# A change to a kernel

A Trainium2 kernel in raw Bass. Each change is traced through the code before it is run; then its result is given, and at the end why.

## The inputs

From the reference program:

~~~python
D_MODEL = 1024
BATCH = 1
SEQ = 256
DEPTH = 2
CHUNK = 64
N_META = 16
Q_BLOCK = 128
PAD = Q_BLOCK - N_META
N_A_LAYERS = DEPTH // 2
N_B_LAYERS = DEPTH - N_A_LAYERS
RMS_EPS = 1e-6
GN_EPS = 1e-5
ROPE_THETA = 10000.0
MASK_VALUE = -1e30
RET_HEADS = 4
RET_QK_DIM = D_MODEL // RET_HEADS
RET_V_DIM = 2 * D_MODEL // RET_HEADS
RET_IN = 2 * RET_HEADS * RET_QK_DIM + 2 * RET_HEADS * RET_V_DIM
MLA_HEADS = 8
MLA_NOPE = 128
MLA_ROPE = 64
MLA_V = 128
MLA_Q_RANK = 768
MLA_KV_RANK = 512
FFN_HIDDEN = ((8 * D_MODEL + 3 * 256 - 1) // (3 * 256)) * 256
DEPTH_2 = 1
H_A = 8
HD_A = 64
W_A = H_A * HD_A
MOBA_BLOCK = 256
MOBA_TOPK = 3
Q_CHUNK = 64
NUM_BUCKETS = 32
MAX_EXACT = NUM_BUCKETS // 2
MAX_DISTANCE = 128
H_B = 4
HD_B = 128
W_B = H_B * HD_B
CONV_K = 4
DN_CHUNK = 64
N_GROUPS = 4
EXPERTS_PER_GROUP = 8
TOPK_IN_GROUP = 2
D_FF_EXPERT = 256
D_IN = 3 * W_A + 4 * W_B + 2 * H_B + 2 * D_MODEL
N_MOD = 6
EPS = 1e-6
NEG = -1e30
_drawn_inputs = setup_inputs
def setup_inputs(seed=0):
    out = dict(first_inputs(seed))
    for name, value in second_inputs(seed + 1).items():
        if name != "x":
            out[name + "_2"] = value
    return out
def setup_inputs(seed=0):
    import zlib
    import numpy as np
    out = dict(_drawn_inputs(seed))
    spreads = {}
    factors = {'norm_mix_g': 3.749,
     'norm_ffn_g': 4.391,
     'ret_gn_g': 8.0,
     'mla_norm_kv_g': 8.0,
     'mla_kv_a_norm_g': 8.0,
     'mla_q_a_norm_g': 8.0,
     'rel_bias_2': 3.152,
     'final_norm_w_2': 7.78,
     'norm1_w_2': 8.0,
     'norm2_w_2': 4.781,
     'b_mod_2': 3.458,
     'onorm_w_2': 8.0,
     'b_rg_2': 8.0,
     'b_re_2': 23.304}
    for name, (base, spread) in spreads.items():
        noise = np.random.default_rng([zlib.crc32(name.encode()), seed]).standard_normal(out[name].shape)
        drawn = base * np.exp(spread * noise) if base else spread * noise
        out[name] = jnp.asarray(drawn.astype(out[name].dtype))
    for name, factor in factors.items():
        out[name] = (out[name] * factor).astype(out[name].dtype)
    return out
~~~

## The kernel

This version passes the check below. Parts that the changes do not touch are left out, as marked.

~~~python
from contextlib import ExitStack
import numpy as np
import concourse.bass as bass
from concourse import mybir
F32 = mybir.dt.float32
F32R = mybir.dt.float32r
ALU = mybir.AluOpType
ACT = mybir.ActivationFunctionType
AX = mybir.AxisListType.X
P = 128
D = 1024
DT = D // P
META, SEQ = 16, 256
T0 = META + SEQ
TOK = [(0, META), (META, META + P), (META + P, T0)]
PAD = P - META
# ... lines 17 to 19 left out
RH, RDK, RDV = 4, 256, 512
MH, NOPE, ROPE = 8, 128, 64
QR, KVR = 768, 512
QT, KVT = QR // P, KVR // P
FF = 2816
FT = FF // P
AH, AHD = 8, 64
BH, BHD = 4, 128
CONV = 4
NG, EPG, EF = 4, 8, 256
NE = NG * EPG
BUCKETS = 32
# ... lines 32 to 40 stand in the diff
VEC = {}
_at = 0
for _name, _n in [("c", DT), ("b_mod", MODS * DT), ("mix0", DT), ("ffn0", DT), ("gn", 16), ("kv", DT), ("mix1", DT),
# ... lines 44 to 50 left out
_at = 0
SC_W = T0 + SEQ + P
# ... lines 53 to 60 stand in the diff
UNITS = (MODS * D * D + D * (2 * RH * RDK + 2 * RH * RDV) + RH * RDV * D + D * (KVR + P) + D * QR + KVR * MH * 256
         + QR * MH * (NOPE + ROPE) + D * D + 2 * 3 * D * FF
# ... lines 63 to 70 stand in the diff
EXPERTS_FIRST = UNITS - PAIRS * PAIR_UNITS
assert PAIR_UNITS == SLOTS
def constants():
    f = np.float32
    tab = np.zeros((P, NTAB), f)
    def put(name, a, rows=P):
        tab[:rows, TAB[name]:TAB[name] + a.shape[1]] = a
# ... lines 78 to 87 left out
    pos = np.arange(T0) + PAD
# ... lines 89 to 92 left out
        at = TAB["decay"] + h * SC_W
# ... lines 94 to 96 left out
    m = np.where(seen.T, 0.0, NEG)
    put("mask", np.concatenate([m[META:META + P, :META + P], m[META + P:, :]], axis=1))
# ... lines 99 to 105 stand in the diff
    put("half1", np.broadcast_to(i[:, None] >= CHUNK, (P, P)))
    lv = [((i[None, :] >> n) & 1 == 1) & ((i[:, None] >> n) == (i[None, :] >> n) - 1) for n in range(6)]
    put("level", np.concatenate(lv, axis=1))
# ... lines 109 to 111 left out
    b = np.where(n < 16, n, np.minimum(large, BUCKETS - 1))
    b = np.where(d < 0, BUCKETS, b)
# ... lines 114 to 119 stand in the diff
    k, f = w.shape
    b = w.reshape(k // P, P, f // P, P).transpose(2, 0, 1, 3).reshape(-1, UB, P, P)
    return b.transpose(0, 2, 1, 3).reshape(-1, P, UNIT)
def wide_units(w):
    k, f = w.shape
    b = w.reshape(k // P, P, f // 512, 512).transpose(2, 0, 1, 3).reshape(-1, UB // 4, P, 512)
    return b.transpose(0, 2, 1, 3).reshape(-1, P, UNIT)
def pair_units(a, b):
    k, f = a.shape
    both = np.stack([a.reshape(k, f // P, P), b.reshape(k, f // P, P)], axis=2)
    return narrow_units(both.reshape(k, 2 * f))
def weight_stream(i):
    r = i["ret_w_in"][0]
    qk = [r[:, base + h * RDK:base + (h + 1) * RDK] for h in range(RH) for base in (0, RH * RDK)]
    kva = i["mla_w_kv_a"]
# ... lines 135 to 148 stand in the diff
                                           axis=0).reshape(D, D)))
    out.append(narrow_units(i["w_out_2"][0]))
    gate, up = i["w_e_gate_2"][0].reshape(NE, D, EF), i["w_e_up_2"][0].reshape(NE, D, EF)
# ... lines 152 to 157 left out
    return np.concatenate(out, axis=0)
# ... lines 159 to 171 left out
    return np.concatenate(parts, axis=1)
def build(nc, weights, vectors_in, tables_in, tokens_in, rel_bias, skew, out):
    with ExitStack() as ctx:
        def sb(name, *shape):
            return ctx.enter_context(nc.sbuf_tensor(name, list(shape), F32))
        def sem(name):
            return ctx.enter_context(nc.semaphore(name))
        ring = sb("ring", P, SLOTS, UNIT)
        vec = sb("vec", P, NVEC)
        tab = sb("tab", P, NTAB)
        h = sb("h", P, DT, T0)
        sq = sb("sq", P, DT, T0)
# ... lines 184 to 189 stand in the diff
        eps_t = sb("eps_t", P, 4)
        zero_w = sb("zero_w", P, P)
        rt = sb("rt", P, 640)
        rounds_t = ctx.enter_context(nc.sbuf_tensor("rounds_t", [P, 1], mybir.dt.int32))
        with ExitStack() as twins:
            hn = twins.enter_context(nc.sbuf_tensor("hn", [P, DT, T0], F32))
            arena = twins.enter_context(nc.sbuf_tensor("arena", [P, 23400], F32))
        hn_lo = ctx.enter_context(nc.sbuf_tensor("hn_low", [P, DT, T0], F32R))
# ... lines 198 to 211 left out
        qk = carve(4 * RH, T0, at=0)
# ... lines 213 to 242 left out
        gates = carve(16, SEQ)
# ... lines 244 to 247 left out
        X = carve(NP, P)
# ... lines 249 to 268 left out
        bias_w = v_r.rearrange("p a b -> p (a b)")[0:AH, 0:512]
        o_a = carve(4, SEQ, at=delta_at)
        p_a = carve(2, MOBA_W)
# ... lines 272 to 278 stand in the diff
        e_act = carve(2, P)
        e_in = carve(DT, P)
# ... lines 281 to 304 left out
        bank = [ctx.enter_context(nc.psum_tensor(f"bank{n}", [P, 512], F32)) for n in range(8)]
        SLOT_W = SEQ
        def turned_act(k, n):
            return bank[1][:, SEQ + k * P:SEQ + (k + n) * P]
        def V(name, k=0, n=1):
# ... lines 310 to 321 stand in the diff
        made = {}
        def S(name):
            if name not in made:
                made[name] = sem(name)
            return made[name]
        def done(n):
            return n + 1
        def freed(n):
            return n // BANKS + 1
        def wait_stored(eng, n):
            eng.wait_ge(evacuated[n % BANKS], freed(n))
        at = {}
        n = 0
        for name, count in [("qk", 4 * RH)]:
# ... lines 336 to 338 left out
        n += 3 * RH
        for hh in range(RH):
# ... lines 341 to 352 stand in the diff
        norm_sq, norm_out = {}, {}
        a = b = 0
# ... lines 355 to 359 left out
        ALL = slice(0, T0)
        block = ctx.enter_context(nc.Block())
        @block.sync
# ... lines 363 to 368 stand in the diff
            with sp.Fori(1, rounds) as r:
                for s in range(SLOTS):
                    sp.wait_ge(unit_begun, (r - 1) * SLOTS + s + 2)
                    load(s, weights[bass.ds(r * SLOTS + s, 1)].rearrange("a p n -> (a p) n"))
            for u in range(rounds * SLOTS, UNITS):
                sp.wait_ge(unit_begun, u - SLOTS + 2)
                load(u % SLOTS, weights[u])
            sp.wait_ge(S("rounds_ready"), 1)
            more = sp.value_load(rounds_t[0:1, 0:1], min_val=1, max_val=SEQ // CAP)
            first = UNITS - PAIRS * SLOTS
            with sp.If(more > 1):
                with sp.Fori(1, more) as r:
                    with sp.Fori(0, PAIRS) as pair:
                        for s in range(SLOTS):
                            sp.wait_ge(unit_begun, (r * PAIRS + pair) * SLOTS + (first + s - SLOTS + 2))
# ... lines 384 to 390 left out
        def _(pool):
# ... lines 392 to 404 left out
            def low(layer, n, turn=None):
                count = layer * FFN_UNITS + n + 1
# ... lines 407 to 417 left out
        def _(pe):
            mm = nc.tensor.matmul
            pos = [0, 0]
            def weight(turn=None, per_turn=0):
                blk = pos[0]
                pos[0] += 1
                unit, place = divmod(blk, UB)
                slot = unit % SLOTS
# ... lines 426 to 445 left out
            def wide(K, stationary, tiles, ready=None):
# ... lines 447 to 451 left out
                for k in range(K):
                    if ready:
                        ready(k)
                    unit, half = divmod(pos[0] // 4, 2)
                    pos[0] += 4
                    slot = unit % SLOTS
                    if half == 0:
                        pe.wait_ge(slot_loaded[slot], 16 * (unit // SLOTS + 1))
                    for j, (lo, hi) in enumerate(tiles):
                        last = mm(bank[(t + j) % BANKS][0:hi - lo, :], stationary(k)[:, lo:hi],
                                  ring[:, slot, half * 512:(half + 1) * 512], start=k == 0, stop=k == K - 1)
                        if half == 0 and j == 0:
                            last.then_inc(unit_begun, 1)
                        if k == K - 1:
                            last.then_inc(tile_done, 1)
            def norm_sum(name, K, cols):
                for k in range(K):
                    pe.wait_ge(squared, norm_sq[name] + k + 1)
                    last = mm(bank[7][:, 0:cols], ones, sq[:, k, 0:cols], start=k == 0, stop=k == K - 1)
# ... lines 471 to 498 stand in the diff
                for d in range(4):
                    wait_stored(pe, at["av", hh] + d)
                    last = mm(bank[6][:, 0:T0], ones, o_r[:, 4 * hh + d, :], start=d == 0, stop=d == 3)
# ... lines 502 to 543 left out
            def split_tile(layer, first, K, high, low, cols, ready=None, turn=None):
# ... lines 545 to 549 left out
                for k in range(K):
# ... lines 551 to 555 left out
                    if place == 0:
                        count = layer * FFN_UNITS + n + 1
                        pe.wait_ge(S("w_lo_ready"), count if turn is None else turn * SLOTS + count)
                    cut = slice(place * P, (place + 1) * P)
                    wh, wl = w_hi[:, n % SPLITS, cut], w_lo[:, n % SPLITS, cut]
                    begun = mm(dst[:, 0:cols], wh, high(k), start=k == 0, stop=False)
                    if place == 0:
                        begun.then_inc(unit_begun, 1)
                    mm(dst[:, 0:cols], wh, low(k), start=False, stop=False)
                    last = mm(dst[:, 0:cols], wl, high(k), start=False, stop=k == K - 1)
# ... lines 566 to 571 stand in the diff
                assert pos[0] == first
                high, low = (lambda k: src(hn_hi, k)), (lambda k: src(hn_lo, k))
                for t in range(SLOTS):
                    split_tile(layer, first, DT, high, low, cols,
                               (lambda k: pe.wait_ge(S("hn_split"), layer * DT + k + 1)) if t == 0 else None)
# ... lines 577 to 582 left out
                for t in range(turns * SLOTS, 2 * FT):
                    split_tile(layer, first, DT, high, low, cols)
                for t in range(DT):
                    split_tile(layer, first, FT, lambda k: ff_hi[:, k, 0:cols], lambda k: ff_lo[:, k, 0:cols], cols,
# ... lines 587 to 592 stand in the diff
                narrow(DT, lambda k: hn[:, k, XC], SEQ, normed_ready("mix1", DT) if t == 0 else None)
            norm_sum("ckv", KVT, T0)
# ... lines 595 to 625 left out
            def values(tag, j, pv, v_cols, meta, rows, between):
# ... lines 627 to 632 left out
                if meta:
                    if j:
                        pe.wait_ge(S(tag + "_ptm"), j)
                    nc.tensor.transpose(bank[7][0:META, 0:P], pv[:, 0:META], ident)
# ... lines 637 to 642 stand in the diff
                dst = bank[t % BANKS]
                pe.wait_ge(S(tag + "_pt"), j + 1)
# ... lines 645 to 648 left out
                last = mm(dst[rows, P:SEQ], v[:, o + 1, v_cols], pt[:, 0, SEQ:3 * P], start=False, stop=not meta,
                          skip_group_check=True)
                if meta:
                    pe.wait_ge(S(tag + "_ptm"), j + 1)
                    last = mm(dst[rows, 0:SEQ], v[0:META, 0, v_cols], pt_meta[0:META, 0, :], start=False, stop=True,
                              skip_group_check=True)
                last.then_inc(tile_done, 1)
            def mla_values(j, between):
                if j == 0:
                    wait_stored(pe, at["vm"] + 5)
                values("mla", j, p_m[:, j % 2, :], slice(j * P, (j + 1) * P), True, slice(0, P), between)
# ... lines 660 to 668 stand in the diff
            for tt in range(2):
                for k in range(DT):
# ... lines 671 to 861 left out
            def scatter(g):
                pe.wait_ge(S("out_split"), g * 2 + 2)
                pe.wait_ge(S("sel_t_stored"), g)
                for t in range(DT):
                    cut = slice((t % 4) * P, (t % 4 + 1) * P)
                    dst = bank[4 + t // 2][:, (t % 2) * SEQ:(t % 2 + 1) * SEQ]
                    mm(dst, out_hi[:, t // 4, cut], sel_t[:, 0, :], start=False, stop=False, skip_group_check=True)
                    last = mm(dst, out_lo[:, t // 4, cut], sel_t[:, 0, :], start=False, stop=t % 2 == 1,
                              skip_group_check=True)
# ... lines 871 to 915 left out
            pe.wait_ge(S("moe_added"), DT)
            norm_sum("final2", DT, SEQ)
# ... lines 918 to 930 stand in the diff
                    fn(sq[:, k, 0:cols], src(k), ACT.Square).then_inc(squared, 1)
                act.wait_ge(summed, norm_no[name] + 1)
                if norm_no[name]:
                    act.wait_ge(normed, norm_out[norm_k[norm_no[name] - 1][0]] + 1)
# ... lines 935 to 949 stand in the diff
                for j, (lo, hi) in enumerate(TOK):
                    src, free = take()
                    fn(v_r[0:hi - lo, j, g * RDV:(g + 1) * RDV], src[0:hi - lo, :], ACT.Copy).then_inc(free, 1)
            def gn_root(hh):
                act.wait_ge(S("gn_var"), hh + 1)
                fn(rms[:, :], bank[7][:, 0:T0], ACT.Sqrt, bias=eps_col(GN_EPS), scale=1.0 / RDV).then_inc(S("gn_root"), 1)
# ... lines 956 to 958 left out
            for hh in range(RH):
# ... lines 960 to 966 left out
                for d in range(4):
                    src, free = take()
                    fn(o_r[:, 4 * hh + d, :], src[:, 0:T0], ACT.Copy).then_inc(free, 1)
            gn_square(RH - 1)
            gn_root(RH - 1)
            def high(layer, n, turn=None):
                more = lambda v, per: v if turn is None else turn * per + v
                u = FFN_FIRST[layer] + n
                act.wait_ge(slot_loaded[u % SLOTS], more(16 * (u // SLOTS + 1), 16))
                if n >= SPLITS:
                    act.wait_ge(unit_begun, more(u - SPLITS + 2, SLOTS))
                fn(w_hi[:, n % SPLITS, :], ring[:, u % SLOTS, :], ACT.Copy).then_inc(S("w_hi_ready"), 1)
# ... lines 979 to 988 stand in the diff
                    fn(x(hn_hi), x(hn), ACT.Copy).then_inc(S("hn_hi_ready"), 1)
                turns = 2 * FT // SLOTS
                def gate(pair, turn=None):
                    t = first_tile + 2 * pair
                    more = lambda n, per: n if turn is None else turn * per + n
                    act.wait_ge(tile_done, more(done(t), SLOTS))
                    act.wait_ge(S("ff_split"), more(layer * FT + pair + 1, SLOTS // 2))
                    fn(ff_gate[:, pair % 2, 0:cols], bank[t % BANKS][:, 0:cols], ACT.Silu).then_inc(evacuated[t % BANKS], 1)
# ... lines 997 to 1003 left out
            def with_high(layer, first):
# ... lines 1005 to 1010 left out
                    wait_stored(act, first + k)
# ... lines 1012 to 1017 stand in the diff
                fn(ckv[:, t, :], src[:, 0:T0], ACT.Copy).then_inc(free, 1)
            tile[0] = at["qa"]
            for t in range(QT):
                src, free = take()
                fn(cq[:, t, :], src[:, 0:SEQ], ACT.Copy).then_inc(free, 1)
            norm("ckv", lambda k: ckv[:, k, :], KVT, T0, KVR, lambda k: wait_stored(act, at["kva"] + k))
            norm("cq", lambda k: cq[:, k, :], QT, SEQ, QR, lambda k: wait_stored(act, at["qa"] + k))
            for t in range(MH):
                src, free = take()
                fn(k_m[:, t, :], src[:, 0:T0], ACT.Copy).then_inc(free, 1)
            for g in range(2):
                for j, (lo, hi) in enumerate(TOK):
                    src, free = take()
                    fn(v_m[0:hi - lo, j, g * 512:(g + 1) * 512], src[0:hi - lo, :], ACT.Copy).then_inc(free, 1)
            for t in range(MH):
                src, free = take()
                fn(q_m[:, t, :], src[:, 0:SEQ], ACT.Copy).then_inc(free, 1)
            def attention(tag, heads, probs, parts, stat, pt, store):
                for i in range(heads + 1):
# ... lines 1037 to 1043 left out
                    if i >= 1:
                        j = i - 1
# ... lines 1046 to 1066 stand in the diff
            fn(M("sp", 0, 8), M("abs", 0, 8), ACT.Exp, scale=-1.0)
            fn(M("ea", 0, 8), V("alog", 0, 8), ACT.Exp).then_inc(act_step, 1)
            act.wait_ge(act_step, 1)
            fn(M("sp", 0, 8), M("sp", 0, 8), ACT.Ln, bias=eps_t[:, 2:3]).then_inc(S("softplus_ln"), 1)
            tile[0] = at["qkvb"]
# ... lines 1072 to 1075 left out
            for t in range(12):
                src, free = take()
                fn(raw_b[:, t, CONV - 1:], src[:, 0:SEQ], ACT.Copy).then_inc(free, 1)
# ... lines 1079 to 1091 left out
            tile[0] = at["qka"]
# ... lines 1093 to 1107 left out
                t = tile[0] - at["gates"]
# ... lines 1109 to 1134 left out
            for c in range(4):
                act.wait_ge(S("ob_done"), c + 1)
                fn(o_b[:, :, c * CHUNK:(c + 1) * CHUNK], bank[5][:, 0:BH * CHUNK].rearrange("p (a b) -> p a b", a=BH),
                   ACT.Copy).then_inc(S("ob_stored"), 1)
# ... lines 1139 to 1145 left out
            def moba_store(j):
                src, free = take()
# ... lines 1148 to 1153 stand in the diff
            act.wait_ge(S("top_diff"), 1)
            fn(router("t_exp"), router("t_diff"), ACT.Exp).then_inc(S("top_exp"), 1)
# ... lines 1156 to 1187 left out
        def _(dve):
            tt_, ts_, stt = nc.vector.tensor_tensor, nc.vector.tensor_scalar, nc.vector.scalar_tensor_tensor
            steps = [0]
            def link(ins):
                steps[0] += 1
                ins.then_inc(dve_step, 1)
                dve.wait_ge(dve_step, steps[0])
            def take(t):
                dve.wait_ge(tile_done, done(t))
                return bank[t % BANKS], evacuated[t % BANKS]
            def spread(a, n):
                return a.unsqueeze(1).to_broadcast([a.shape[0], n, a.shape[1]])
# ... lines 1200 to 1204 left out
            def norm_apply(src, dst, gain, K, cols):
                for k in range(K):
                    stt(dst(k), src(k), gain(k), cols, ALU.mult, ALU.mult).then_inc(normed, 1)
            nc.vector.memset(eps_t[:, 0:1], RMS_EPS)
            nc.vector.memset(zero_w[:, :], 0.0)
            for n in range(2):
# ... lines 1211 to 1238 stand in the diff
                    dve.wait_ge(S("roped"), pair)
                tt_(rope_t[:, 0, :], a[:, 0:T0], C("cos_r", 0, T0), ALU.mult)
                tt_(rope_t[:, 1, :], a[:, 0:T0], C("sin_r", 0, T0), ALU.mult).then_inc(free, 1)
                a, free = take(t + 1)
                tt_(rope_t[:, 2, :], a[:, 0:T0], C("sin_r", 0, T0), ALU.mult)
                tt_(rope_t[:, 3, :], a[:, 0:T0], C("cos_r", 0, T0), ALU.mult).then_inc(free, 1)
                wait_stored(dve, t + 1)
                tt_(qk[:, 2 * pair, :], rope_t[:, 0, :], rope_t[:, 2, :], ALU.subtract)
                tt_(qk[:, 2 * pair + 1, :], rope_t[:, 1, :], rope_t[:, 3, :], ALU.add).then_inc(S("roped"), 1)
            def gn_centre(hh):
                dve.wait_ge(S("gn_mean"), hh + 1)
                a = o_r[:, 4 * hh:4 * hh + 4, :]
                stt(a, spread(bank[6][:, 0:T0], 4), -1.0 / RDV, a, ALU.mult, ALU.add).then_inc(S("gn_centred"), 1)
# ... lines 1252 to 1265 left out
                    dve.wait_ge(tile_done, done(at["av", hh - 2] + 3))
# ... lines 1267 to 1275 left out
            def add_tiles(first, cols, dst):
                for k in range(DT):
                    src, free = take(first + k)
                    tt_(dst(k), dst(k), src[:, 0:cols], ALU.add).then_inc(free, 1)
            add_tiles(at["wo0"], T0, lambda k: h[:, k, :])
            def feed_forward(layer, cols, src, dst):
                name = f"ffn{layer}"
                norm_scale(name, cols)
                for k in range(DT + 1):
                    if k < DT:
                        stt(dst(hn, k), src(k), V(name, k), rstd[:, 0:cols], ALU.mult, ALU.mult).then_inc(normed, 1)
# ... lines 1287 to 1292 stand in the diff
                    t = first + 2 * pair + 1
                    more = lambda n, per: n if turn is None else turn * per + n
                    dve.wait_ge(tile_done, more(done(t), SLOTS))
                    dve.wait_ge(evacuated[(t - 1) % BANKS], more(freed(t - 1), SLOTS // BANKS))
# ... lines 1297 to 1299 left out
                    tt_(x, x, bank[t % BANKS][:, 0:cols], ALU.mult).then_inc(evacuated[t % BANKS], 1)
                    dve.wait_ge(evacuated[t % BANKS], more(freed(t), SLOTS // BANKS))
                    nc.vector.tensor_copy(tile(ff_hi), x).then_inc(S("ff_hi_ready"), 1)
                    dve.wait_ge(S("ff_hi_ready"), more(layer * FT + pair + 1, SLOTS // 2))
# ... lines 1304 to 1309 left out
            feed_forward(0, T0, lambda k: h[:, k, :], lambda a, k: a[:, k, :])
            add_tiles(at["down0"], T0, lambda k: h[:, k, :])
# ... lines 1312 to 1317 stand in the diff
                for q in range(4):
                    of, to = slice(32 * q, 32 * q + 32), slice(32 * (q ^ 1), 32 * (q ^ 1) + 32)
# ... lines 1320 to 1322 left out
                tt_(dst, mrope_t[:, 0, 0:cols], mrope_t[:, 1, 0:cols], ALU.add).then_inc(S("q_roped"), 1)
# ... lines 1324 to 1326 left out
            def rotate_tile(t, dst, c0, cols):
                src, sem_free = take(t)
                rotate(src, (sem_free, freed(t)), dst, c0, cols)
            rotate_tile(at["kva"] + KVT, krope[:, 0, :], 0, T0)
# ... lines 1331 to 1335 left out
                rotate_tile(at["qr"] + t, qrope[:, t, :], META, SEQ)
# ... lines 1337 to 1360 left out
            def mla_front(i, src, dst):
                return stt(dst, src[:, 0:MLA_W], scale, C("mask", 0, MLA_W), ALU.mult, ALU.add)
# ... lines 1363 to 1370 stand in the diff
            feed_forward(1, SEQ, lambda k: h[:, k, XC], lambda a, k: a[:, k, XC])
# ... lines 1372 to 1377 stand in the diff
            nc.vector.memset(raw_b[:, :, 0:CONV - 1], 0.0)
            dve.wait_ge(S("ba_done"), 1)
# ... lines 1380 to 1383 left out
            stt(M("abs", 0, 8), M("a", 0, 8), -1.0, M("a", 0, 8), ALU.mult, ALU.max).then_inc(S("ba_split"), 1)
# ... lines 1385 to 1387 left out
            stt(M("g", 0, 8), M("sp", 0, 8), -1.0, M("ea", 0, 8), ALU.mult, ALU.mult).then_inc(S("g_ready"), 1)
# ... lines 1389 to 1418 left out
            def half(a, j):
# ... lines 1420 to 1451 left out
            def level(lv):
# ... lines 1453 to 1497 left out
            def ob_norm(j):
                ob = o_b.rearrange("p a b -> p (a b)")
                if j < 4:
                    if j == 0:
                        dve.wait_ge(S("ob_rooted"), 1)
                    part = obsq[:, j * SEQ:(j + 1) * SEQ]
# ... lines 1504 to 1540 left out
            def first_of_max(values, n, top, hit, first, one, shape):
                link(red(router(top), values, AX, ALU.max))
                link(tt_(shape(hit), values, per_token(router(top), n), ALU.is_equal))
                iota = C("iota", 0, 16).rearrange("p (a b) -> p a b", a=2)[:, :, 0:n]
# ... lines 1545 to 1664 left out
~~~

## The check

Each version is built for the chip and then run in the instruction-level simulator with its race detector on. The run must end, and the outputs must be finite and agree with the reference within bounds. A version can fail by a data race, a semaphore race, a deadlock, NaN or inf, wrong values, a read of memory that it has not written, or a refusal by the build. The simulator fills memory that was never written with NaN and refuses most reads of bytes that still belong to an earlier tile.

## Change 1, to the kernel above

~~~diff
--- before.py
+++ after.py
@@ -32,9 +32,10 @@
 CAP = 64
 PAIRS = NE // 2
 FAR = 1000.0
+UB = 8
 MODS = 6
-MOD_GROUPS = 3
-UB = 8
+MOD_GROUPS = MODS * D // 512
+MOD_UNITS = D * 512 // (UB * P * P)
 UNIT = UB * P
 SLOTS = 12
 BANKS = 4
@@ -53,8 +54,8 @@
 MLA_W = (META + P) + T0
 MOBA_W = P + SEQ
 for _name, _n in [("cos_r", T0), ("sin_r", T0), ("decay", RH * SC_W), ("cos_m", T0), ("sin_m", T0), ("mask", MLA_W),
-                  ("ident", P), ("ones", P), ("upto", P), ("chunk", P), ("half0", P), ("half1", P),
-                  ("level", 6 * P), ("bucket", 512), ("iota", 2 * 8), ("before", P), ("slot", CAP)]:
+                  ("ident", P), ("upto", P), ("chunk", P), ("half0", P), ("half1", P),
+                  ("level", 6 * P), ("bucket", 512), ("iota", 2 * 8), ("before", P), ("slot", CAP), ("quad", 2)]:
     TAB[_name] = _at
     _at += _n
 NTAB = _at
@@ -63,8 +64,8 @@
          + D * (3 * 512 + 3 * 512 + 512 + 2 * D) + 2 * 512 * D + D * D + NE * 3 * D * EF) // (P * UNIT)
 SPLITS = 4
 FFN_UNITS = 3 * D * FF // (P * UNIT)
-FFN_FIRST = [(MODS * D * D + D * (2 * RH * RDK + 2 * RH * RDV) + RH * RDV * D) // (P * UNIT)]
-FFN_FIRST.append(FFN_FIRST[0] + FFN_UNITS + (D * (KVR + P) + D * QR + KVR * MH * 256 + QR * MH * (NOPE + ROPE)
+FFN_FIRST = [(D * (2 * RH * RDK + 2 * RH * RDV) + RH * RDV * D) // (P * UNIT) + 2 * MOD_UNITS]
+FFN_FIRST.append(FFN_FIRST[0] + FFN_UNITS + 8 * MOD_UNITS + (D * (KVR + P) + D * QR + KVR * MH * 256 + QR * MH * (NOPE + ROPE)
                                              + D * D) // (P * UNIT))
 PAIR_UNITS = 2 * 3 * D * EF // (P * UNIT)
 GATE_UP_UNITS = DT
@@ -99,7 +100,6 @@
     i = np.arange(P)
     same = (i[:, None] // CHUNK) == (i[None, :] // CHUNK)
     put("ident", np.eye(P))
-    put("ones", np.ones((P, P)))
     put("upto", same & (i[:, None] <= i[None, :]))
     put("chunk", same)
     put("half0", np.broadcast_to(i[:, None] < CHUNK, (P, P)))
@@ -114,6 +114,7 @@
     put("bucket", np.arange(BUCKETS + 1)[:, None] == b[None, :], BUCKETS + 1)
     put("iota", np.broadcast_to(np.tile(np.arange(8), 2), (P, 16)))
     put("before", i[:, None] < i[None, :])
+    put("quad", np.broadcast_to(i[:, None] % 32 == 0, (P, 2)))
     put("slot", np.broadcast_to(np.arange(CAP), (P, CAP)))
     return tab
 def narrow_units(w):
@@ -135,14 +136,16 @@
     kvb = i["mla_w_kv_b"].reshape(KVR, MH, 2, P)
     qb = i["mla_w_q_b"][0].reshape(QR, MH, NOPE + ROPE)
     w = i["w_in_2"][0]
-    out = [wide_units(i["w_mod_2"][0]), narrow_units(np.concatenate(qk, axis=1)), wide_units(r[:, 2048:4096]),
+    m = wide_units(i["w_mod_2"][0]).reshape(MOD_GROUPS, MOD_UNITS, P, UNIT)
+    mods = lambda a, b: m[a:b].reshape(-1, P, UNIT)
+    out = [narrow_units(np.concatenate(qk, axis=1)), wide_units(r[:, 2048:4096]),
            narrow_units(r[:, 4096:]), narrow_units(i["ret_w_o"][0]),
-           pair_units(i["ffn_w1"][0], i["ffn_w3"][0]), narrow_units(i["ffn_w2"][0]),
+           mods(0, 2), pair_units(i["ffn_w1"][0], i["ffn_w3"][0]), narrow_units(i["ffn_w2"][0]), mods(2, 4),
            narrow_units(np.concatenate([kva, kva[:, KVR:]], axis=1)), narrow_units(i["mla_w_q_a"][0]),
            narrow_units(kvb[:, :, 0].reshape(KVR, D)), wide_units(kvb[:, :, 1].reshape(KVR, D)),
            narrow_units(qb[:, :, :NOPE].reshape(QR, D)), narrow_units(qb[:, :, NOPE:].reshape(QR, MH * ROPE)),
-           narrow_units(i["mla_w_o"][0]),
-           pair_units(i["ffn_w1"][1], i["ffn_w3"][1]), narrow_units(i["ffn_w2"][1]),
+           mods(4, 8), narrow_units(i["mla_w_o"][0]), mods(8, 10),
+           pair_units(i["ffn_w1"][1], i["ffn_w3"][1]), narrow_units(i["ffn_w2"][1]), mods(10, 12),
            narrow_units(w[:, 1536:3072]), narrow_units(w[:, :1024]), wide_units(w[:, 1024:1536]),
            narrow_units(w[:, 3072:3584]), narrow_units(w[:, 3592:])]
     out.append(narrow_units(np.concatenate([i["w_up_a_2"][0].reshape(512, DT, P), i["w_up_b_2"][0].reshape(512, DT, P)],
@@ -184,6 +187,8 @@
         rms = sb("rms", P, T0)
         rstd = sb("rstd", P, T0)
         mod = sb("mod", P, MODS * DT)
+        mod_part = sb("mod_part", P, 2, 512)
+        ones = sb("ones", P, P)[:, :]
         relb = sb("relb", P, AH)
         small = sb("small", P, 160)
         stats = sb("stats", P, 8 * (MH + AH))
@@ -272,7 +277,6 @@
         pt_a = carve(1, 3 * P)
         m_up = carve(DT, SEQ)
         up_t = carve(2, SEQ)
-        mod_diag = hn[:, :, :].rearrange("p a b -> p (a b)")[:, 0:512].rearrange("p (a b) -> p a b", a=4)
         h_tok = carve(2, D, at=0)
         sel = carve(2, P)
         e_gate = carve(2, P)
@@ -310,12 +314,13 @@
             return vec[:, VEC[name] + k:VEC[name] + k + n]
         def C(name, k=0, n=P, rows=P):
             return tab[0:rows, TAB[name] + k:TAB[name] + k + n]
-        ident, ones = C("ident"), C("ones")
+        ident = C("ident")
         slot_loaded = [sem(f"slot_loaded{s}") for s in range(SLOTS)]
         unit_begun = sem("unit_begun")
         tile_done = sem("tile_done")
         evacuated = [sem(f"evacuated{b}") for b in range(BANKS)]
-        vec_loaded, tab_loaded, tok_loaded = sem("vec_loaded"), sem("tab_loaded"), sem("tok_loaded")
+        vec_loaded, tab_loaded = sem("vec_loaded"), sem("tab_loaded")
+        tok_loaded = [sem(f"tok_loaded{half}") for half in range(2)]
         rel_loaded = sem("rel_loaded")
         squared, summed, rooted, normed = sem("squared"), sem("summed"), sem("rooted"), sem("normed")
         dve_step, act_step = sem("dve_step"), sem("act_step")
@@ -341,12 +346,22 @@
             at["gate", hh] = n
             at["av", hh] = n + 4
             n += 8
-        for name, count in [("wo0", DT), ("ffn0", 2 * FT), ("down0", DT), ("kva", KVT + 1), ("qa", QT), ("kn", MH),
-                            ("vm", 6), ("qn", MH), ("qr", 4), ("am", MH), ("wo1", DT), ("ffn1", 2 * FT),
-                            ("down1", DT), ("qkvb", 12), ("qka", 8), ("va", 2), ("z", BH), ("gates", 16),
+        for name, count in [("wo0", DT), ("mod0", 4), ("ffn0", 2 * FT), ("down0", DT), ("mod2", 4), ("kva", KVT + 1),
+                            ("qa", QT), ("kn", MH), ("vm", 6), ("qn", MH), ("qr", 4), ("am", 2 * MH), ("wo1", DT),
+                            ("mod8", 4), ("ffn1", 2 * FT), ("down1", DT), ("mod10", 4), ("qkvb", 12), ("qka", 8), ("va", 2), ("z", BH), ("gates", 16),
                             ("aa", AH), ("up", 2 * DT), ("wout", DT)]:
             at[name] = n
             n += count
+        def am(j):
+            return at["am"] + 2 * j + 1
+        mod_summed, mod_joined = {}, {}
+        for g in range(MOD_GROUPS):
+            if 4 <= g < 8:
+                mod_summed[g] = at["am"] + 4 * (g - 4)
+                mod_joined[g] = mod_summed[g] + 2
+            else:
+                mod_summed[g] = at[f"mod{g // 2 * 2}"] + g % 2
+                mod_joined[g] = mod_summed[g] + 2
         norm_k = [("mix0", DT), ("ffn0", DT), ("mix1", DT), ("ckv", KVT), ("cq", QT), ("ffn1", DT), ("final", DT),
                   ("n1", DT), ("n2", DT), ("final2", DT)]
         norm_no = {name: j for j, (name, _) in enumerate(norm_k)}
@@ -363,6 +378,8 @@
         def _(sp):
             def load(slot, unit):
                 sp.dma_start(ring[:, slot, :], unit).then_inc(slot_loaded[slot], 16)
+            for half in range(2):
+                sp.wait_ge(tok_loaded[half], 16)
             for s in range(SLOTS):
                 load(s, weights[s])
             rounds = UNITS // SLOTS
@@ -471,28 +488,48 @@
                 last.then_inc(summed, 1)
             def normed_ready(name, extra=0):
                 return lambda k: pe.wait_ge(normed, norm_out[name] + extra + k + 1)
-            pe.wait_ge(S("c_silu"), 1)
-            with pe.Fori(0, MODS * DT // SLOTS) as r:
-                for b in range(MOD_GROUPS):
-                    pe.wait_ge(S("mod_read"), r * MOD_GROUPS + b + 1)
-                    for k in range(DT):
-                        slot, part = divmod(b * DT + k, 2)
-                        if part == 0:
-                            pe.wait_ge(slot_loaded[slot], r * 16 + 16)
-                        last = mm(bank[b][:, :], small[:, k:k + 1].to_broadcast([P, P]),
-                                  ring[:, slot, part * 512:(part + 1) * 512], start=k == 0, stop=k == DT - 1)
-                        if part == 0:
-                            last.then_inc(unit_begun, 1)
-                    last.then_inc(S("mod_summed"), 1)
-            pos[0] += MODS * DT * UB
-            pe.wait_ge(rel_loaded, 16)
-            pe.wait_ge(tab_loaded, 16)
-            mm(bank[4][0:AH, :], relb[0:BUCKETS + 1, :], C("bucket", 0, 512, BUCKETS + 1), start=True,
-               stop=True).then_inc(S("bias_sum"), 1)
+            def mod_sum(g):
+                t = pos[1]
+                pos[1] += 1
+                assert t == mod_summed[g]
+                wait_stored(pe, t - BANKS)
+                for k in range(DT):
+                    unit, part = divmod(pos[0] // 4, 2)
+                    pos[0] += 4
+                    slot, q = unit % SLOTS, k % 4
+                    if part == 0:
+                        pe.wait_ge(slot_loaded[slot], 16 * (unit // SLOTS + 1))
+                    last = mm(bank[t % BANKS][32 * q:32 * q + 32, :], small[:, k:k + 1].to_broadcast([P, 32]),
+                              ring[:, slot, part * 512:(part + 1) * 512], start=k < 4, stop=k >= 4,
+                              skip_group_check=True)
+                    if part == 0:
+                        last.then_inc(unit_begun, 1)
+                last.then_inc(tile_done, 1)
+            def mod_join(g):
+                t = pos[1]
+                pos[1] += 1
+                assert t == mod_joined[g]
+                wait_stored(pe, t - BANKS)
+                wait_stored(pe, mod_summed[g])
+                for q in range(4):
+                    last = mm(bank[t % BANKS][:, q:q + 1], mod_part[:, g % 2, q * P:(q + 1) * P], C("quad", 0, 1),
+                              start=True, stop=True)
+                last.then_inc(tile_done, 1)
+            def mod_two(g):
+                mod_sum(g)
+                mod_sum(g + 1)
+                mod_join(g)
+                mod_join(g + 1)
+            pe.wait_ge(S("ones_set"), 1)
             norm_sum("mix0", DT, T0)
             ready = normed_ready("mix0")
             for t in range(4 * RH):
                 narrow(DT, lambda k: hn[:, k, :], T0, ready if t == 0 else None)
+                if t == 3:
+                    pe.wait_ge(rel_loaded, 16)
+                    pe.wait_ge(tab_loaded, 16)
+                    mm(bank[4][0:AH, :], relb[0:BUCKETS + 1, :], C("bucket", 0, 512, BUCKETS + 1), start=True,
+                       stop=True).then_inc(S("bias_sum"), 1)
             for g in range(RH):
                 wide(DT, lambda k: hn[:, k, :], TOK)
             def ret_mean(hh):
@@ -566,6 +603,9 @@
                 last.then_inc(tile_done, 1)
             def feed_forward(layer, src, cols):
                 norm_sum(f"ffn{layer}", DT, cols)
+                if layer == 0:
+                    pe.wait_ge(S("c_silu"), 1)
+                mod_two(8 * layer)
                 turns = 2 * FT // SLOTS
                 start = list(pos)
                 first = FFN_FIRST[layer] * UB
@@ -587,6 +627,7 @@
                                (lambda k: pe.wait_ge(S("ff_split"), 2 + layer * FT + k + 1)) if t == 0 else None)
             feed_forward(0, lambda a, k: a[:, k, :], T0)
             norm_sum("mix1", DT, T0)
+            mod_two(2)
             for t in range(KVT + 1):
                 narrow(DT, lambda k: kvn[:, k, :], T0, normed_ready("mix1") if t == 0 else None)
             for t in range(QT):
@@ -637,6 +678,8 @@
                     nc.tensor.transpose(bank[7][0:META, P:2 * P], pv[:, second:second + META],
                                         ident).then_inc(S(tag + "_turnedm"), 1)
                 between()
+                if meta:
+                    (mod_join if j % 2 else mod_sum)(4 + j // 2)
                 t = pos[1]
                 pos[1] += 1
                 wait_stored(pe, t - BANKS)
@@ -660,9 +703,10 @@
             attention("mla", MH, mla_score, mla_values)
             for t in range(DT):
                 narrow(MH, lambda k: o_m[:, k, :], SEQ,
-                       (lambda k: wait_stored(pe, at["am"] + k)) if t == 0 else None)
+                       (lambda k: wait_stored(pe, am(k))) if t == 0 else None)
             feed_forward(1, lambda a, k: a[:, k, XC], SEQ)
             norm_sum("final", DT, SEQ)
+            mod_two(10)
             norm_sum("n1", DT, SEQ)
             hb = lambda k: hn[:, k, 0:SEQ]
             narrow(DT, hb, SEQ, lambda k: pe.wait_ge(S("hb_ready"), k + 1))
@@ -918,13 +962,23 @@
         @block.scalar
         def _(act):
             fn = nc.scalar.activation
+            for half in range(2):
+                cut = slice(4 * half, 4 * half + 4)
+                act.dma_start(h[:, cut, :], tokens_in[:, cut, :]).then_inc(tok_loaded[half], 16)
             act.dma_start(vec[:, :], vectors_in).then_inc(vec_loaded, 16)
+            act.dma_start(tab[:, :], tables_in).then_inc(tab_loaded, 16)
             tile = [0]
             def take():
                 t = tile[0]
                 tile[0] += 1
                 act.wait_ge(tile_done, done(t))
                 return bank[t % BANKS], evacuated[t % BANKS]
+            def mod_store(g):
+                if g >= 2:
+                    act.wait_ge(tile_done, done(mod_joined[g - 2]))
+                t = mod_summed[g]
+                act.wait_ge(tile_done, done(t))
+                fn(mod_part[:, g % 2, :], bank[t % BANKS][:, :], ACT.Copy).then_inc(evacuated[t % BANKS], 1)
             def norm(name, src, K, cols, width, ready, eps=RMS_EPS):
                 for k in range(K):
                     ready(k)
@@ -935,15 +989,11 @@
                 fn(rms[:, 0:cols], bank[7][:, 0:cols], ACT.Sqrt, bias=eps_col(eps), scale=1.0 / width).then_inc(rooted, 1)
             def eps_col(eps):
                 return eps_t[:, 0:1] if eps == RMS_EPS else eps_t[:, 1:2]
+            act.wait_ge(S("eps_set"), 1)
+            norm("mix0", lambda k: h[:, k, :], DT, T0, D,
+                 lambda k: act.wait_ge(tok_loaded[k // 4], 16) if k % 4 == 0 else None)
             act.wait_ge(vec_loaded, 16)
             fn(small[:, 0:DT], V("c", 0, DT), ACT.Silu).then_inc(S("c_silu"), 1)
-            act.wait_ge(slot_loaded[SLOTS // 3], 16)
-            act.dma_start(tab[:, :], tables_in).then_inc(tab_loaded, 16)
-            act.wait_ge(slot_loaded[SLOTS - 1], 16)
-            act.dma_start(h[:, :, :], tokens_in).then_inc(tok_loaded, 16)
-            act.wait_ge(tok_loaded, 16)
-            act.wait_ge(S("eps_set"), 1)
-            norm("mix0", lambda k: h[:, k, :], DT, T0, D, lambda k: None)
             tile[0] = at["v"]
             act.wait_ge(S("skew_written"), 16)
             for g in range(RH):
@@ -979,10 +1029,13 @@
             def feed_forward(layer, first_tile, cols, src):
                 name = f"ffn{layer}"
                 res = at["wo0"] if layer == 0 else at["wo1"]
-                act.wait_ge(tile_done, done(at["av", RH - 1] + 3 if layer == 0 else at["am"] + MH - 1))
-                for n in range(SPLITS):
+                act.wait_ge(tile_done, done(at["av", RH - 1] + 3 if layer == 0 else am(MH - 1)))
+                for n in range(SPLITS - 1):
                     high(layer, n)
                 norm(name, src, DT, cols, D, lambda k: wait_stored(act, res + k))
+                mod_store(8 * layer)
+                mod_store(8 * layer + 1)
+                high(layer, SPLITS - 1)
                 for k in range(DT):
                     act.wait_ge(normed, norm_out[name] + k + 1)
                     x = (lambda a: a[:, k, :]) if layer == 0 else (lambda a: a[:, k, XC])
@@ -1012,6 +1065,8 @@
                 return ready
             feed_forward(0, at["ffn0"], T0, lambda k: h[:, k, :])
             norm("mix1", lambda k: h[:, k, :], DT, T0, D, with_high(0, at["down0"]))
+            mod_store(2)
+            mod_store(3)
             tile[0] = at["kva"]
             for t in range(KVT):
                 src, free = take()
@@ -1046,21 +1101,26 @@
                         act.wait_ge(S(tag + "_turned"), j + 1)
                         fn(pt[:, 0, :], bank[6][:, 0:3 * P], ACT.Copy).then_inc(S(tag + "_pt"), 1)
                         store(j)
-            tile[0] = at["am"]
             def mla_store(j):
+                if j % 2 == 0:
+                    mod_store(4 + j // 2)
+                tile[0] = am(j)
                 src, free = take()
                 fn(o_m[:, j, :], src[:, 0:SEQ], ACT.Copy).then_inc(free, 1)
             attention("mla", MH, p_m, [(0, META + P), (META + P, MLA_W)], lambda i: stats[:, 8 * i:8 * i + 8],
                       pt_m, mla_store)
             feed_forward(1, at["ffn1"], SEQ, lambda k: h[:, k, XC])
             norm("final", lambda k: h[:, k, XC], DT, SEQ, D, with_high(1, at["down1"]))
+            mod_store(10)
+            mod_store(11)
             def shifted(name, shift, ready):
                 norm(name, lambda k: h[:, k, XC], DT, SEQ, D, ready)
                 for k in range(DT):
                     act.wait_ge(normed, norm_out[name] + k + 1)
                     fn(hn[:, k, 0:SEQ], hn[:, k, 0:SEQ], ACT.Identity,
                        bias=mod[:, shift * DT + k:shift * DT + k + 1]).then_inc(S("hb_ready"), 1)
-            act.wait_ge(S("mod_ready"), 2)
+            for g in range(2):
+                wait_stored(act, mod_joined[g])
             shifted("n1", 0, lambda k: act.wait_ge(normed, norm_out["final"] + k + 1))
             act.wait_ge(S("ba_split"), 1)
             fn(M("beta", 0, 8), M("b", 0, 8), ACT.Sigmoid).then_inc(S("beta_ready"), 1)
@@ -1148,6 +1208,8 @@
                 r = slice(AHD * (j % 2), AHD * (j % 2) + AHD)
                 fn(o_a[r, j // 2, :], src[r, 0:SEQ], ACT.Copy).then_inc(free, 1)
             attention("moba", AH, p_a, [(0, P), (P, MOBA_W)], lambda i: stats[:, 64 + 8 * i:72 + 8 * i], pt_a, moba_store)
+            for g in (6, 7):
+                wait_stored(act, mod_joined[g])
             shifted("n2", 3, lambda k: wait_stored(act, at["wout"] + k))
             act.wait_ge(S("group_diff"), 1)
             fn(router("g_exp"), router("g_diff"), ACT.Exp).then_inc(S("group_exp"), 1)
@@ -1211,28 +1273,22 @@
                 nc.vector.memset(eps_t[:, 2 + n:3 + n], 1.0).then_inc(S("ff_split"), 1)
             nc.vector.memset(eps_t[:, 1:2], GN_EPS).then_inc(S("eps_set"), 1)
             dve.wait_ge(vec_loaded, 16)
-            for b in range(MOD_GROUPS):
-                nc.vector.memset(small[:, DT + b:DT + b + 1], 0.0).then_inc(S("mod_read"), 1)
-            dve.wait_ge(tab_loaded, 16)
-            with dve.Fori(0, MODS * DT // SLOTS) as r:
-                for b in range(MOD_GROUPS):
-                    turn = r * MOD_GROUPS + b
-                    dve.wait_ge(S("mod_summed"), turn + 1)
-                    tt_(mod_diag, bank[b][:, :].rearrange("p (a b) -> p a b", a=4), spread(ident, 4),
-                        ALU.mult).then_inc(S("mod_read"), 1)
-                    dve.wait_ge(S("mod_read"), turn + (MOD_GROUPS + 1))
-                    nc.vector.tensor_reduce(mod[:, bass.ds(turn * 4, 4)], mod_diag, AX, ALU.add)\
-                        .then_inc(S("mod_reduced"), 1)
-                    dve.wait_ge(S("mod_reduced"), turn + 1)
-            link(tt_(mod[:, :], mod[:, :], V("b_mod", 0, MODS * DT), ALU.add))
-            for part, gain in ((1, "n1"), (4, "n2")):
+            nc.vector.memset(ones, 1.0).then_inc(S("ones_set"), 1)
+            def mod_add(g):
+                src, free = take(mod_joined[g])
+                tt_(mod[:, 4 * g:4 * g + 4], src[:, 0:4], V("b_mod", 4 * g, 4), ALU.add).then_inc(free, 1)
+            def mod_scale(part, gain):
+                for g in (2 * part, 2 * part + 1):
+                    wait_stored(dve, mod_joined[g])
                 a = mod[:, part * DT:(part + 1) * DT]
-                stt(a, a, 1.0, V(gain, 0, DT), ALU.add, ALU.mult).then_inc(S("mod_ready"), 1)
-            dve.wait_ge(S("bias_sum"), 1)
-            nc.vector.tensor_copy(bias_w, bank[4][0:AH, :]).then_inc(S("bias_row"), 1)
+                link(stt(a, a, 1.0, V(gain, 0, DT), ALU.add, ALU.mult))
             norm_scale("mix0", T0)
             norm_apply(lambda k: h[:, k, :], lambda k: hn[:, k, :], lambda k: V("mix0", k), DT, rstd[:, :])
+            dve.wait_ge(tab_loaded, 16)
             for pair in range(2 * RH):
+                if pair == 2:
+                    dve.wait_ge(S("bias_sum"), 1)
+                    nc.vector.tensor_copy(bias_w, bank[4][0:AH, :]).then_inc(S("bias_row"), 1)
                 t = at["qk"] + 2 * pair
                 a, free = take(t)
                 if pair:
@@ -1287,6 +1343,8 @@
                     if k:
                         dve.wait_ge(S("hn_hi_ready"), layer * DT + k)
                         tt_(dst(hn_lo, k - 1), dst(hn, k - 1), dst(hn_hi, k - 1), ALU.subtract).then_inc(S("hn_split"), 1)
+                mod_add(8 * layer)
+                mod_add(8 * layer + 1)
                 first = at[name]
                 turns = 2 * FT // SLOTS
                 def product(pair, turn=None):
@@ -1312,6 +1370,8 @@
             norm_scale("mix1", T0)
             norm_apply(lambda k: h[:, k, :], lambda k: kvn[:, k, :], lambda k: V("kv", k), DT, rstd[:, :])
             norm_apply(lambda k: h[:, k, :], lambda k: hn[:, k, :], lambda k: V("mix1", k), DT, rstd[:, :])
+            mod_add(2)
+            mod_add(3)
             def rotate(src, free, dst, c0, cols):
                 c, s = C("cos_m", c0, cols), C("sin_m", c0, cols)
                 tt_(mrope_t[:, 0, 0:cols], src[:, 0:cols], c, ALU.mult)
@@ -1363,8 +1423,10 @@
             def mla_turned(j):
                 dve.wait_ge(S("mla_turnedm"), j + 1)
                 if j:
-                    dve.wait_ge(tile_done, done(at["am"] + j - 1))
+                    dve.wait_ge(tile_done, done(am(j - 1)))
                 nc.vector.tensor_copy(pt_meta[0:META, 0, :], bank[7][0:META, 0:SEQ]).then_inc(S("mla_ptm"), 1)
+                if j % 2:
+                    mod_add(4 + j // 2)
             attention("mla", MH, mla_front, p_m, [(0, META + P), (META + P, MLA_W)],
                       lambda i: stats[:, 8 * i:8 * i + 8], mla_turned)
             add_tiles(at["wo1"], SEQ, lambda k: h[:, k, XC])
@@ -1372,6 +1434,10 @@
             add_tiles(at["down1"], SEQ, lambda k: h[:, k, XC])
             norm_scale("final", SEQ)
             norm_apply(lambda k: h[:, k, XC], lambda k: h[:, k, XC], lambda k: V("final", k), DT, rstd[:, 0:SEQ])
+            mod_add(10)
+            mod_add(11)
+            mod_scale(1, "n1")
+            mod_scale(4, "n2")
             norm_scale("n1", SEQ)
             norm_apply(lambda k: h[:, k, XC], lambda k: hn[:, k, 0:SEQ],
                        lambda k: mod[:, DT + k:DT + k + 1], DT, rstd[:, 0:SEQ])
~~~

### Trace

1. Hunks in order.
- Constants: `MOD_GROUPS` becomes 12, and `MOD_UNITS` is 4.
- `TAB`: drops "ones", gains "quad" of width 2.
- `FFN_FIRST` and `weight_stream`: modulation weights move into six places in the stream.
- SBUF: `mod_part` [P,2,512] and a `ones` tensor are added; `mod_diag` goes.
- Semaphores: `tok_loaded` becomes two; the four `mod_*` semaphores go; `ones_set` is added.
- Tile table: mod0, mod2, mod8 and mod10 get 4 tiles each; "am" doubles to 16.
- sync: waits for tokens before loading weights.
- PE: `mod_sum`, `mod_join`, `mod_two`; the bias matmul moves behind qk tile 3.
- ACT: early DMAs and norm, `mod_store`, and `high` split 3 + 1.
- DVE: `ones` memset, `mod_add`, `mod_scale`, bias copy at pair 2.

2. Does the stream order match the unit numbers? A unit is 131072 elements. qk, v and gate take 48, ret_w_o 16, and mods(0,2) 8, so `FFN_FIRST[0]` = 72. The FFN takes 66, mods(2,4) occupy 138..145, and kva to qr takes 5+6+8+9 = 28, ending at 174. mods(4,8) occupy 174..189, w_o 190..197 and mods(8,10) 198..205, so the next FFN starts at 206. The formula gives 72+66+32+36 = 206. `assert pos[0] == first` sees 512+64 = 576 = 72*8. These agree.

3. Do tile numbers agree? Every insertion is a multiple of 4, so bank phase is kept. In MLA, head j uses `at["am"]`+2j for modulation and +2j+1 for values. Sum 4 is +0 (j=0), join 4 is +2 (j=1), sum 7 is +12 (j=6), and join 7 is +14 (j=7). These equal `mod_summed` and `mod_joined`. `am(j)` replaces each printed old use.

4. Arithmetic of `mod_sum`: k=0..3 use `start=k < 4` on partitions 32q..32q+31, and k=4..7 add there. Would the start for q=1 wipe q=0's written bits? The Trainium skill's PSUM page says a first matmul clears its bank only on the quadrants written, and M=32 touches one quadrant. All 128 rows by 512 columns are written before `mod_store` reads them. `mod_join` contracts over partitions with "quad", which is one at p = 0, 32, 64 and 96, so it adds the four partials once. Column q holds outputs 512g+128q+m, matching `mod[:, 4 * g:4 * g + 4]` and b_mod at 4g. Each join column is one complete matmul, so the next start clears bits it no longer needs.

5. Operand legality: output starts are 0, 32, 64 and 96. `mod_add` has one PSUM input and one SBUF input. `mod_store` copies PSUM to SBUF in F32.

6. Startup: ACT issues both token DMAs, and Square at k=0 and k=4 waits for the half it needs. PE waits `ones_set`; ACT waits `eps_set`. `small` is written after the vec wait, and PE waits `c_silu` before `mod_two(0)`. The old `tab_loaded` wait before modulation is replaced on DVE before roping and on PE at t==3, before ident or quad is used. sync waits only on DMAs that ACT issues with no wait in front.

7. The moved bias matmul: PE issues it after qk tile 3, and DVE waits `bias_sum` after pairs 0 and 1 have released tiles 0..3, so neither waits in a circle. Could retention write bank 4 before the copy reads it? The copy raises `bias_row`. ACT waits `skew_written` before storing values, and later wide tiles wait on ACT's releases. The DMA between `bias_row` and `skew_written` is in left-out lines. Independently, the first wide tile needs qk tile 12's release, issued on DVE after the copy, and DVE is strict FIFO.

8. FFN prefetch: can `high` starve? Unit u loads at `unit_begun` >= u-10. Units 72..74 need up to 64, reached by the last wo0 unit. Unit 75 needs 65, which is the first modulation unit, and that sits behind `norm_sum("ffn0")`. Four prefetches before the norm would lock; the code runs `range(SPLITS - 1)` there and `high(layer, SPLITS - 1)` after the two stores. Layer 1: units 206..208 need 198, which wo1's last unit, 197, supplies.

9. `mod_two(0)`: the sums wait for wo0 tiles 4 and 5, which DVE adds before feed_forward. The joins wait for ACT's stores, reached after Sqrt without waiting on DVE's normalised tiles. DVE reaches `mod_add` after the hn loop, whose `hn_hi_ready` waits ACT meets after `high(3)`. FFN tiles 0..3 then wait on two ACT and two DVE releases. Groups 2, 8 and 10 follow the same pattern with down0, wo1 and down1.

10. MLA circle: DVE's `mla_turned(1)` now waits for join 4. PE issues it after `between()` and needs the release of sum 4. ACT gives that in `mla_store(0)`, after its pt copy for head 0, without needing head 1's values. `mla_ptm` is raised before `mod_add`, so values(1) is not held by it. A middle trip, j=3: join 5 at +6 needs tile +2 released by `mod_add(4)` and sum 5 released in `mla_store(2)`. At j=7, join 7 needs `mod_add(6)` and `mla_store(6)`. Could `between()` wait on DVE work queued behind `mod_add`? Its body and the rest of the loop are left out; no printed line shows such a wait.

11. `mod_part` reuse: `mod_store(g)` waits for `tile_done` of join g-2 before overwriting that half. PE's completion increment on the join's last matmul covers all four reads, as matmuls complete in order. PE reads each half only after `wait_stored(pe, mod_summed[g])`.

12. Consumers of `mod`: ACT waits joins 0 and 1 for part 0, and 6 and 7 for part 3. `mod_scale` waits 2,3 and 8,9, and `link` waits for each result before its use as a pointer scalar. Releases on a bank stay ordered because tile t waits for t-4, so ACT and DVE increments cannot be mistaken for each other.

13. Space: growth is 4096+512+8-512 = 4104 bytes per partition. Left-out allocations prevent an exact total. The printed ring 49152, arena 93600, h/sq/hn 26112 and tab 25032 plus small tensors come to about 205 KB, with `hn_lo` taking addresses released by `twins`; no overflow is shown.

14. Weighing: no printed line yields a fault. The riskiest new access is `mod_part` crossing ACT and PE, closed by `act.wait_ge(tile_done, done(mod_joined[g - 2]))` and `wait_stored(pe, mod_summed[g])`. The remaining doubt is DVE's new wait inside MLA beside an unseen `between()`. The forecast is a pass.

Verdict before the run: it passes the check (chance of passing: 80 in 100).

### Result

The version passed the check. It also gave the right result on a Trainium2 chip.

## Why change 1 passed

A near version deadlocked:

~~~text
DeadlockException: Deadlock detected!
simulate(): machine quiescent with 47 timeline(s) still parked — deadlock:
  core 0 I-1333: parked on SemWait { wait: SyncWait { sync_type: semaphore, id: 123, ant_name: Some("squared"), wait_mode: sem_ge_imm, wait_value: Some(9), wait_reg: None }, receive_overhead_ns: 29 }
  core 0 I-426: parked on SemWait { wait: SyncWait { sync_type: semaphore, id: 136, ant_name: Some("w_hi_ready"), wait_mode: sem_ge_reg, wait_value: None, wait_reg: Some("Pool_tmp_423") }, receive_overhead_ns: 35 }
[cut]
~~~

From that version to this one:

~~~diff
--- before.py
+++ after.py
@@ -1031,9 +1031,10 @@
                 res = at["wo0"] if layer == 0 else at["wo1"]
                 act.wait_ge(tile_done, done(at["av", RH - 1] + 3 if layer == 0 else am(MH - 1)))
-                for n in range(SPLITS):
+                for n in range(SPLITS - 1):
                     high(layer, n)
                 norm(name, src, DT, cols, D, lambda k: wait_stored(act, res + k))
                 mod_store(8 * layer)
                 mod_store(8 * layer + 1)
+                high(layer, SPLITS - 1)
                 for k in range(DT):
                     act.wait_ge(normed, norm_out[name] + k + 1)
~~~

The place most easily broken is the weight prefetch in front of the feed-forward norm. The code decides the case: unit u is loaded only after `unit_begun` reaches u − 10 (`u - SLOTS + 2`, with `SLOTS` 12).

The change puts eight modulation units between the last `wo0` unit and `FFN_FIRST[0]` = 72, and PE begins those only behind `norm_sum("ffn0")`. Before the norm `unit_begun` can therefore reach 64. Units 72, 73 and 74 need 62, 63 and 64. Unit 75 needs 65, the first matmul of `mod_sum(0)`. So `range(SPLITS - 1)` before the norm, and `high(layer, SPLITS - 1)` after both stores, keep the kernel running. Layer 1 repeats this: unit 209 needs 199, while `wo1` ends at count 198.

In the near version all four `high` calls precede `norm`. ACT waits for unit 75, the load waits for `unit_begun` 65, and PE waits for ACT's squares. The message shows one timeline parked on `squared` at 9, which is the first ffn0 square after mix0's eight. The parked ACT and sync waits are cut, so those two links come from the code. The `w_hi_ready` wait is likely a downstream victim.

In the earlier kernel the units directly before the feed-forward were `wo0`'s own, begun without this norm, so four prefetches were safe there.

The trace in hindsight. Step 8 decided it. It asked whether `high` could starve, found that "Unit 75 needs 65, which is the first modulation unit", and closed the question on the 3 + 1 split, which is the line that separates the near version from this one. Recomputed against the code, one detail is false: step 1 says the modulation weights move into six places, but `weight_stream` calls `mods` in five, (0, 2), (2, 4), (4, 8), (8, 10) and (10, 12). Step 2 counts the units of the first four correctly, so nothing later rests on the slip.

Step 10 left open whether `between()` waits on DVE work queued behind `mod_add`, and step 13 left open the exact space total. Both rested on left-out lines; the pass settles both for this build. The first half of step 7 also leaned on left-out DMA lines, and its second argument, the release of qk tile 12, carries it. Step 14 named `mod_part` as the riskiest access, although the tighter margin is step 8's.

To carry over. When new units are inserted into a ring-fed weight stream ahead of a consumer that prefetches, compute the begin count that each prefetch's load needs. Then check that the instructions raising that count do not stand behind work the prefetching engine issues later.
